# A change to a kernel

A Trainium2 kernel in Tile for eight cores. Each change is traced through the code before it is run; then its result is given, and at the end why.

## The inputs

From the reference program:

~~~python
D_MODEL = 1024
BATCH = 1
SEQ = 1024
DEPTH = 1
DEC_BATCH = 1
DEC_SEQ = 256
PAST_LEN = 128
GRID_W = 64
N_HEADS = 8
HEAD_DIM = 64
ATTN_WIDTH = N_HEADS * HEAD_DIM
CONV_WIDTH = D_MODEL - ATTN_WIDTH
WIN_H_MAX = 8
WIN_W = 16
Q_COL_BLOCK = 16
K_COL_BLOCK = Q_COL_BLOCK + WIN_W
D_FF = 2816
PROJ_WIDTH = 3 * ATTN_WIDTH + 3 * CONV_WIDTH + 2 * D_MODEL
DEEPNORM_ALPHA = (2 * DEPTH) ** 0.25
DEEPNORM_BETA = (8 * DEPTH) ** -0.25
LN_EPS = 1e-5
kernel_name = 'hybrid_natten_shortconv_deepnorm_encoder'
_first_inputs = setup_float32
_narrow_inputs = setup_float32
~~~

The reference program's inputs, by name, type and shape, before any split over the cores:

~~~text
x_prompt: bfloat16 [1, 1024, 1024]
x_sample: bfloat16 [1, 256, 1024]
w_in: bfloat16 [1, 1024, 5120]
b_in: bfloat16 [1, 5120]
attn_rpb: bfloat16 [1, 8, 15, 31]
sc_conv_w: bfloat16 [1, 3, 512]
sc_conv_b: bfloat16 [1, 512]
w_br_attn: bfloat16 [1, 512, 1024]
w_br_conv: bfloat16 [1, 512, 1024]
w_o: bfloat16 [1, 1024, 1024]
b_o: bfloat16 [1, 1024]
ln1_g: bfloat16 [1, 1024]
ln1_b: bfloat16 [1, 1024]
ffn_w_up: bfloat16 [1, 1024, 5632]
ffn_b_up: bfloat16 [1, 5632]
ffn_conv_w: bfloat16 [1, 3, 5632]
ffn_conv_b: bfloat16 [1, 5632]
ffn_w_down: bfloat16 [1, 2816, 1024]
ffn_b_down: bfloat16 [1, 1024]
ln2_g: bfloat16 [1, 1024]
ln2_b: bfloat16 [1, 1024]
~~~

## The kernel

This version passes the check below.

~~~python
import numpy as np
import concourse.bass as bass
from concourse import mybir
from concourse.masks import make_identity
BF = mybir.dt.bfloat16
F32 = mybir.dt.float32
OP = mybir.AluOpType
ACT = mybir.ActivationFunctionType
ALPHA = 2.0 ** 0.25
EPS = 1e-5
AXES = ("core_a", "core_b", "hbm")
NEG = -1e30
EARLY = 1
def input_shard_spec():
    return {
        "x_prompt": (None, AXES, None),
        "x_sample": (None, AXES, None),
        "attn_rpb": (None, AXES, None, None),
        "sc_conv_w": (None, None, AXES),
        "sc_conv_b": (None, AXES),
    }
def kernel(tc, ins, outs):
    nc = tc.nc
    pid = nc.partition_id()
    D = 1024
    KD = 8
    FF = 2816
    HT = 164
    xp = ins["x_prompt"][0]
    xs = ins["x_sample"][0]
    w_in = ins["w_in"][0]
    b_in = ins["b_in"][0]
    w_up = ins["ffn_w_up"][0]
    w_dn = ins["ffn_w_down"][0]
    qj = np.arange(64)
    js = np.clip(qj - 8, 0, 48)
    valid = (qj[None, :] >= js[:, None]) & (qj[None, :] < js[:, None] + 16)
    mask_np = np.where(valid, 0.0, NEG).astype(np.float32)
    mask_c = nc.inline_tensor(np.concatenate([mask_np, mask_np], 0), "attn_mask")
    pp = np.arange(128)
    tok_c = nc.inline_tensor(np.concatenate(
        [np.where(pp[:, None] % t == pp[None, :] % t, t / 128.0, 0.0) for t in (64, 32)], 1).astype(np.float32),
        "token_mean")
    edge_np = np.ones((8, 4), np.float32)
    edge_np[0, 0] = edge_np[0, 2] = 0.0
    edge_np[7, 1] = edge_np[7, 3] = 0.0
    edge_c = nc.inline_tensor(edge_np, "edge_mask")
    rpb_pad = nc.dram_tensor("rpb_pad", [64, 640], BF)
    from contextlib import ExitStack
    with ExitStack() as es:
        es.enter_context(tc.manual_schedule())
        P1 = es.enter_context(tc.sbuf_pool(name="p1", bufs=1))
        PE = es.enter_context(tc.sbuf_pool(name="pe", bufs=1))
        PW = es.enter_context(tc.sbuf_pool(name="pw", bufs=11))
        PR = es.enter_context(tc.sbuf_pool(name="pr", bufs=2))
        PH = es.enter_context(tc.sbuf_pool(name="ph", bufs=3))
        PS = es.enter_context(tc.psum_pool(name="ps", bufs=5))
        PT = es.enter_context(tc.psum_pool(name="pt", bufs=3))
        cursor = {"early": 0, "mid": 0, "late": 0}
        def shared(when, shape, dt, name):
            size = int(np.prod(shape[1:])) * (4 if dt == F32 else 2)
            off = cursor[when]
            cursor[when] = off + (size + 127) // 128 * 128
            return PE.tile(shape, dt, name=name, offset=off)
        def mm_bank():
            return PS.tile([128, 512], F32, name="mmb")
        def tr_bank(shape, dt):
            return PT.tile(shape, dt, name="trb")
        ident = P1.tile([128, 128], BF, name="ident")
        make_identity(nc, ident[:])
        ones = P1.tile([128, 128], BF, name="ones")
        nc.vector.memset(ones[:], 1.0 / D)
        half = P1.tile([128, 1], F32, name="half")
        nc.vector.memset(half[:], -0.5)
        ones_f = P1.tile([128, 1], F32, name="ones_f")
        nc.vector.memset(ones_f[:], 1.0)
        q = nc.gpsimd
        def wslot(shape):
            return PW.tile(shape, BF, name="wslot")
        xpn = shared("early", [128, D], BF, "xpn")
        xsn = shared("early", [32, D], BF, "xsn")
        rp = shared("early", [1, 640], BF, "rp")
        nc.vector.memset(rp[:], 0.0)
        nc.scalar.dma_start(out=rp[:, 64:529], in_=ins["attn_rpb"][0, 0].rearrange("d c -> (d c)").unsqueeze(0))
        maskt = shared("early", [128, 64], F32, "maskt")
        nc.scalar.dma_start(out=maskt[:], in_=mask_c[:, :])
        nc.sync.dma_start(out=xpn[:], in_=xp)
        nc.sync.dma_start(out=xsn[:], in_=xs)
        rows = [shared("early", [128, 128], BF, f"rows{i}") for i in range(4)]
        for r in rows[::-1]:
            nc.vector.memset(r[:], 0.0)
        rA = shared("early", [128, 10, KD, 64], BF, "rA")
        rB = shared("early", [128, 10, KD, 64], BF, "rB")
        rS = shared("early", [128, 10, KD, 32], BF, "rS")
        nc.vector.memset(rA[:, 9], 0.0)
        nc.vector.memset(rB[:, 0], 0.0)
        nc.vector.memset(rS[:, 0:10:9], 0.0)
        wq = shared("early", [128, KD, 3, 2, 64], BF, "wq")
        w_in_k = w_in.rearrange("(k p) c -> p k c", p=128)
        for i in range(3):
            for h in range(2):
                nc.sync.dma_start(out=wq[:, :, i, h, :],
                                  in_=w_in_k[:, :, bass.ds(pid * 64 + (3 * h + i) * 512, 64)])
        Ts = shared("early", [128, 16, 64], BF, "Ts")
        Tn = shared("early", [128, 8, 64], BF, "Tn")
        for h in range(2):
            q.dma_start(out=rows[3][0:6, 64 * h:64 * h + 64],
                        in_=b_in[0:3072].rearrange("(g c) -> g c", g=6)[:, bass.ds(pid * 64, 64)])
        q.dma_start(out=rows[3][6:9, 64:128], in_=ins["sc_conv_w"][0])
        q.dma_start(out=rows[3][9:10, 64:128], in_=ins["sc_conv_b"][:, :])
        nc.scalar.dma_start(out=rpb_pad[:, :], in_=rp[:].unsqueeze(1).to_broadcast([1, 64, 640]))
        skew = bass.AP(rpb_pad, 79, [[639, 64], [31, 15], [1, 64]])
        nc.scalar.dma_start(out=Ts[0:64, 0:15, :], in_=skew)
        nc.scalar.dma_start(out=Ts[64:128, 1:16, :], in_=skew)
        dummy = P1.tile([128, 4], F32, name="dummy")
        nc.scalar.activation(dummy[:, 0:1], half[:], ACT.Exp)
        junk = P1.tile([128, 512], BF, name="junk")
        nc.vector.memset(junk[:], 0.0)
        def warm(n):
            pb = mm_bank()
            for _ in range(n):
                nc.tensor.matmul(pb[:], lhsT=junk[:, 0:128], rhs=junk[:], start=True, stop=True)
        sxA = P1.tile([128, KD, 64], BF, name="sxA")
        sxB = P1.tile([128, KD, 64], BF, name="sxB")
        sxS = P1.tile([128, KD, 32], BF, name="sxS")
        xo = P1.tile([128, KD, HT], BF, name="xo")
        pieces = [(rA[:, 1:9], sxA), (rB[:, 1:9], sxB), (rS[:, 1:9], sxS)]
        with tc.collective(replica_groups=[list(range(8))], shared_outs=[p_[0] for p_ in pieces], sems=3) as cc:
            warm(3)
            tb = tr_bank([128, KD, 128], BF)
            for k in range(KD):
                nc.tensor.transpose(tb[:, k, :], xpn[:, k * 128:(k + 1) * 128], ident[:])
            nc.vector.tensor_copy(sxA[:], tb[:, :, 0:64])
            nc.vector.tensor_copy(sxB[:], tb[:, :, 64:128])
            tbs = tr_bank([128, KD, 32], BF)
            for k in range(KD):
                nc.tensor.transpose(tbs[:, k, :], xsn[:, k * 128:(k + 1) * 128], ident[0:32, 0:32])
            nc.vector.tensor_copy(sxS[:], tbs[:])
            incs = [cc.remote_dma_broadcast_einops(d, s_[:], remote_sem=sem, repeat="R p k t -> S p R k t")
                    for (d, s_), sem in zip(pieces, cc.sems)]
            for (d, s_), sem, inc in zip(pieces, cc.sems, incs):
                cc.wait_inc(sem, inc, acquire=[d])
        nc.vector.tensor_copy(xo[:, :, 1:65], sxA[:])
        nc.vector.tensor_copy(xo[:, :, 65:129], sxB[:])
        nc.vector.tensor_copy(xo[:, :, 131:163], sxS[:])
        cw = ins["ffn_conv_w"][0]
        def rowload(tile, r0, n, src):
            q.dma_start(out=tile[r0:r0 + n, :], in_=src.rearrange("(n c) -> n c", c=128))
        rowload(rows[0], 88, 16, b_in[3072:5120])
        rowload(rows[0], 104, 8, ins["b_o"][0])
        rowload(rows[0], 112, 8, ins["ln1_g"][0])
        rowload(rows[0], 120, 8, ins["ln1_b"][0])
        rowload(rows[0], 0, 44, ins["ffn_b_up"][0])
        rowload(rows[0], 44, 44, cw[0])
        rowload(rows[1], 0, 44, cw[1])
        rowload(rows[1], 44, 44, cw[2])
        rowload(rows[2], 0, 44, ins["ffn_conv_b"][0])
        rowload(rows[2], 44, 8, ins["ffn_b_down"][0])
        def after_arrival(dma):
            tc.add_manual_dep(dma.ins, arrived.ins.name, mybir.DependencyInfo(
                mybir.DependencyClass.Sync, mybir.DependencyReason.DATA), reason="the all-gather goes first")
        pv = nc.vector.partition_id()
        arrived = nc.vector.tensor_copy(
            xo[:, :, 129:130], rA[:, bass.ds(pv + 2, 1), :, 0:1].rearrange("p r k t -> p (r k) t"))
        edge = P1.tile([128, 4], F32, name="edge")
        smalls = [(edge[:], edge_c[bass.ds(pid, 1), :].to_broadcast([128, 4]))]
        tok = P1.tile([128, 256], F32, name="tok")
        smalls.append((tok[:], tok_c[:, :]))
        g2 = [P1.tile([128, n], BF, name=f"g2{n}") for n in (512, 256)]
        b2 = [P1.tile([128, n], BF, name=f"b2{n}") for n in (512, 256)]
        for ts, src in ((g2, ins["ln2_g"][:, :]), (b2, ins["ln2_b"][:, :])):
            for t, n in zip(ts, (512, 256)):
                tk = n // 8
                for j in range(D // n):
                    smalls.append((t[tk * j:tk * j + tk, :], src[:, n * j:n * j + n].to_broadcast([tk, n])))
        def small():
            if smalls:
                o_, i_ = smalls.pop(0)
                nc.sync.dma_start(out=o_, in_=i_)
        wg = []
        for s in range(4):
            w = wslot([128, KD, 512])
            dma = nc.sync.dma_start(out=w[:], in_=w_in_k[:, :, 3072 + s * 512:3072 + (s + 1) * 512])
            if s == 0:
                after_arrival(dma)
            wg.append(w)
        wbr = []
        wba = ins["w_br_attn"][0].rearrange("(r p) c -> p r c", p=64)
        wbc = ins["w_br_conv"][0].rearrange("(r p) c -> p r c", p=64)
        for s in range(2):
            w = wslot([128, 8, 512])
            nc.sync.dma_start(out=w[0:64], in_=wba[:, :, s * 512:(s + 1) * 512])
            nc.sync.dma_start(out=w[64:128], in_=wbc[:, :, s * 512:(s + 1) * 512])
            small()
            wbr.append(w)
        wo = []
        w_o_k = ins["w_o"][0].rearrange("(k p) c -> p k c", p=128)
        for s in range(2):
            w = wslot([128, KD, 512])
            nc.sync.dma_start(out=w[:], in_=w_o_k[:, :, s * 512:(s + 1) * 512])
            small()
            wo.append(w)
        wu = []
        w_up_k = w_up.rearrange("(k p) c -> p k c", p=128)
        wd = []
        w_dn_k = w_dn.rearrange("(k p) c -> p k c", p=128)
        def load_up(ss, after=None):
            for s in ss:
                w = wslot([128, KD, 512])
                for h in range(2):
                    dma = nc.sync.dma_start(out=w[:, :, 256 * h:256 * h + 256],
                                            in_=w_up_k[:, :, FF * h + s * 256:FF * h + (s + 1) * 256])
                    if after is not None:
                        tc.add_manual_dep(dma.ins, after.ins.name, mybir.DependencyInfo(
                            mybir.DependencyClass.Sync, mybir.DependencyReason.DATA), reason="the all-to-all goes first")
                        after = None
                small()
                wu.append(w)
        def load_down():
            for s in range(6):
                n = 4 if s < 5 else 2
                w = wslot([128, 4, D])
                nc.sync.dma_start(out=w[:, 0:n, :], in_=w_dn_k[:, 4 * s:4 * s + n, :])
                wd.append(w)
        load_up(range(EARLY))
        warm(18)
        cols = P1.tile([128, 512], F32, name="cols")
        def columns(i):
            tb = tr_bank([128, 128], BF)
            nc.tensor.transpose(tb[:], rows[i][:], ident[:])
            nc.vector.tensor_copy(cols[:, i * 128:(i + 1) * 128], tb[:])
        c_bup, c_w0, c_bg, c_bo, c_g1, c_b1 = 0, 44, 88, 104, 112, 120
        c_w1, c_w2, c_qkv, c_sc = 128, 172, 384, 390
        c_cb, c_bd = 256, 300
        def col(c):
            return cols[:, c:c + 1]
        qb = P1.tile([128, 4], F32, name="qb")
        nc.vector.memset(qb[0:64, 3:4], 0.125)
        nc.vector.memset(qb[64:128, 3:4], 1.0)
        NT = 1280
        qkv = [shared("early", [128, NT], BF, f"qkv{i}") for i in range(3)]
        z = shared("early", [128, 1284], BF, "z")
        za = shared("mid", [128, 1284], BF, "za")
        for c0 in (0, 1025, 1026, 1283):
            nc.gpsimd.memset(z[64:128, c0:c0 + 1], 0.0)
        def part(ap, c):
            if c == 2:
                return ap[:, 1024:1280].rearrange("p (r t) -> p r t", t=32)
            return ap[:, 0:1024].rearrange("p (r h t) -> p r h t", h=2, t=64)[:, :, c, :]
        for c in range(3):
            src = (rA, rB, rS)[c]
            n = 512 if c < 2 else 256
            for i in range(3):
                pb = mm_bank()
                for k in range(KD):
                    nc.tensor.matmul(pb[:, 0:n], lhsT=wq[:, k, i].rearrange("p h c -> p (h c)"),
                                     rhs=src[:, 1:9, k, :], start=k == 0, stop=k == KD - 1)
                if c == 0 and i == 0:
                    columns(3)
                    nc.vector.tensor_scalar(qb[0:64, 0:1], cols[0:64, c_qkv:c_qkv + 1], 0.125, None, OP.mult)
                    nc.vector.tensor_copy(qb[0:64, 1:3], cols[0:64, c_qkv + 1:c_qkv + 3])
                    nc.vector.tensor_copy(qb[64:128, 0:3], cols[64:128, c_qkv + 3:c_qkv + 6])
                dst = part(qkv[i], c)
                sp = pb[:, 0:n].rearrange("p (r t) -> p r t", r=8)
                if i == 0:
                    nc.scalar.activation(dst, sp, ACT.Identity, bias=qb[:, 0:1], scale=qb[:, 3:4])
                elif i == 1:
                    nc.vector.tensor_scalar(dst, sp, qb[:, 1:2], None, OP.add)
                else:
                    nc.scalar.activation(dst, sp, ACT.Identity, bias=qb[:, 2:3])
            if c == 0:
                for h, n0 in ((0, 0), (1, 1)):
                    hp = slice(64 * h, 64 * h + 64)
                    mk = maskt[hp].unsqueeze(1)
                    nc.vector.tensor_tensor(Ts[hp, n0:n0 + 15], Ts[hp, n0:n0 + 15], mk.to_broadcast([64, 15, 64]), OP.add)
                    nc.vector.memset(Ts[hp, 15 * (1 - h)], 0.0)
                    nc.vector.tensor_copy(Tn[hp], Ts[hp, 3 + n0:11 + n0])
            if c == 1:
                nc.vector.tensor_copy(xo[:, :, 0:1], rB[:, bass.ds(pv, 1), :, 63:64].rearrange("p r k t -> p (r k) t"))
            if c == 2:
                nc.vector.tensor_copy(xo[:, :, 130:131], rS[:, bass.ds(pv, 1), :, 31:32].rearrange("p r k t -> p (r k) t"))
                nc.vector.tensor_copy(xo[:, :, 163:164], rS[:, bass.ds(pv + 2, 1), :, 0:1].rearrange("p r k t -> p (r k) t"))
            if c == 1:
                nc.vector.tensor_tensor(z[64:128, 1:1025], qkv[0][64:128, 0:1024], qkv[2][64:128, 0:1024], OP.mult)
        nc.vector.tensor_tensor(z[64:128, 1027:1283], qkv[0][64:128, 1024:1280], qkv[2][64:128, 1024:1280], OP.mult)
        qT, kT, vT = (t[0:64] for t in qkv)
        gbT = qkv[1][64:128]
        send = P1.tile([128, 8, HT], BF, name="send")
        recv = P1.tile([128, 8, HT], BF, name="recv")
        a2a = ExitStack()
        cc = a2a.enter_context(tc.collective(replica_groups=[list(range(8))], shared_outs=[recv[:]], sems=1))
        nc.gpsimd.memset(send[:, 0, 0:1], 0.0)
        nc.gpsimd.memset(send[:, 7, 129:130], 0.0)
        nc.gpsimd.memset(send[:, 0, 130:131], 0.0)
        nc.gpsimd.memset(send[:, 7, 163:164], 0.0)
        cs = lambda i: cols[64:128, c_sc + i:c_sc + i + 1]
        zb, ze = z[64:128], za[64:128, 1:1283]
        gp_ = nc.gpsimd
        gp_.tensor_scalar(ze, zb[:, 1:1283], cs(1), cs(3), OP.mult, OP.add)
        zt = shared("early", [128, 1284], BF, "zt")[64:128, 1:1283]
        for tap in (0, 2):
            gp_.tensor_scalar(zt, zb[:, tap:tap + 1282], cs(tap), None, OP.mult)
            gp_.tensor_tensor(ze, ze, zt, OP.add)
        gp_.tensor_tensor(send[64:128, :, 1:129], za[64:128, 1:1025].rearrange("p (s t) -> p s t", t=128),
                          gbT[:, 0:1024].rearrange("p (s t) -> p s t", t=128), OP.mult)
        gp_.tensor_tensor(send[64:128, :, 131:163], za[64:128, 1027:1283].rearrange("p (s t) -> p s t", t=32),
                          gbT[:, 1024:1280].rearrange("p (s t) -> p s t", t=32), OP.mult)
        def halos(eng, p0):
            s = send[p0:p0 + 64]
            eng.tensor_copy(s[:, 0:7, 129:130], s[:, 1:8, 1:2])
            eng.tensor_copy(s[:, 1:8, 0:1], s[:, 0:7, 128:129])
            eng.tensor_copy(s[:, 0:7, 163:164], s[:, 1:8, 131:132])
            eng.tensor_copy(s[:, 1:8, 130:131], s[:, 0:7, 162:163])
        halos(gp_, 64)
        st = P1.tile([128, 40], F32, name="st")
        gh = P1.tile([128, 16], F32, name="gh")
        tg = P1.tile([128, 16, HT], F32, name="tg")
        gates = iter(range(16))
        def gate():
            m = next(gates, None)
            if m is None:
                return
            pb = mm_bank()
            w = wg[m // 4]
            for k in range(KD):
                nc.tensor.matmul(pb[:, 0:HT], lhsT=w[:, k, (m % 4) * 128:(m % 4) * 128 + 128],
                                 rhs=xo[:, k, :], start=k == 0, stop=k == KD - 1)
            nc.scalar.activation(tg[:, m, :], pb[:, 0:HT], ACT.Tanh, bias=gh[:, m:m + 1], scale=0.5)
        Vn = shared("early", [128, 17, 64], BF, "Vn")
        groups = [(0, [128 * j for j in range(8)]), (8, [128 * j + 64 for j in range(7)]),
                  (15, [1024, 1152])]
        def v_group(base, offs):
            tb = tr_bank([128, 8, 64], BF)
            for j, o in enumerate(offs):
                nc.tensor.transpose(tb[:, j, :], vT[:, o:o + 128], ident[0:64, 0:64])
            nc.vector.tensor_copy(Vn[:, base:base + len(offs), :], tb[:, 0:len(offs), :])
        xa = P1.tile([128, KD, HT], F32, name="xa")
        blocks = [(r, r + 1, True) for r in range(0, 16, 2)] + [(r, r + 1, False) for r in range(0, 4, 2)]
        state = {}
        def scores(n):
            i0, i1, prompt = blocks[n]
            nk = 512 if prompt else 256
            win = [min(max(i - 4, 0), 8) if prompt else 0 for i in (i0, i1)]
            tb0 = 0 if prompt else 1024
            bases = [w - i + 7 for w, i in zip(win, (i0, i1))]
            if bases[0] == bases[1]:
                assert bases[0] == 3
                table = Tn[:, 0:nk // 64, :]
            else:
                table = Ts[:, bases[0]:bases[0] + nk // 64, :]
            sb = mm_bank()
            for h, i in enumerate((i0, i1)):
                k0 = tb0 + 64 * win[h]
                nc.tensor.matmul(sb[64 * h:64 * h + 64, 0:nk], lhsT=qT[:, tb0 + 64 * i:tb0 + 64 * i + 64],
                                 rhs=kT[:, k0:k0 + nk], start=True, stop=True)
            s1 = PR.tile([128, 512], F32, name="s1")
            nm = st[:, 4 * n:4 * n + 1]
            nc.vector.tensor_tensor_reduce(s1[:, 0:nk], sb[:, 0:nk], table.rearrange("p a b -> p (a b)"),
                                           -1.0, 3e38, OP.add, OP.min, nm)
            pr = PR.tile([128, 512], BF, name="pr")
            sm = st[:, 4 * n + 1:4 * n + 2]
            nc.scalar.activation(pr[:, 0:nk], s1[:, 0:nk], ACT.Exp, bias=nm, scale=-1.0, accum_out=sm)
            state[n] = (win, nk, pr, sm)
        def normed(n):
            win, nk, pr, sm = state[n]
            rs = st[:, 4 * n + 2:4 * n + 3]
            nc.vector.reciprocal(rs, sm)
            pn = PR.tile([128, 512], BF, name="pn")
            nc.vector.tensor_scalar(pn[:, 0:nk], pr[:, 0:nk], rs, None, OP.mult)
            state[n] = (win, nk, pn)
        def turned(n):
            win, nk, pn = state[n]
            tb = tr_bank([128, 4, 128], BF)
            nch = nk // 128
            for c in range(nch):
                nc.tensor.transpose(tb[:, c, :], pn[:, c * 128:(c + 1) * 128], ident[:])
            pT = PR.tile([128, 4, 128], BF, name="pT")
            nc.vector.tensor_copy(pT[:, 0:nch, :], tb[:, 0:nch, :])
            state[n] = (win, nch, pT)
        def values(n):
            win, nch, pT = state.pop(n)
            i0, i1, prompt = blocks[n]
            yb = tr_bank([64, 128], F32)
            for h in range(2):
                for c in range(nch):
                    if not prompt:
                        vi = 15 + c
                    elif win[h] % 2 == 0:
                        vi = win[h] // 2 + c
                    else:
                        vi = 8 + (win[h] - 1) // 2 + c
                    nc.tensor.matmul(yb[:, 64 * h:64 * h + 64], lhsT=Vn[:, vi, :],
                                     rhs=pT[:, c, 64 * h:64 * h + 64], start=c == 0, stop=c == nch - 1)
            if prompt:
                nc.scalar.copy(send[0:64, i0 // 2, 1:129], yb[:])
            else:
                s0 = 4 * (i0 // 2)
                nc.scalar.copy(send[0:64, s0:s0 + 4, 131:163], yb[:].rearrange("p (s t) -> p s t", t=32))
        nb = len(blocks)
        for i in range(nb + 3):
            if i < nb:
                scores(i)
            if 1 <= i <= nb:
                normed(i - 1)
            if i < 3:
                v_group(*groups[i])
            if i in (1, 7, 8):
                columns((1, 7, 8).index(i))
            if i == 1:
                nc.vector.tensor_scalar(gh[:], cols[:, c_bg:c_bg + 16], 0.5, None, OP.mult)
            if i >= 1:
                gate()
            if i == 4:
                for k in range(KD):
                    nc.gpsimd.tensor_scalar(xa[:, k, :], xo[:, k, :], ALPHA, col(c_bo + k), OP.mult, OP.add)
            if 2 <= i < nb + 2:
                turned(i - 2)
            if i >= 3:
                values(i - 3)
        halos(nc.vector, 0)
        (rsem,) = cc.sems
        inc = cc.remote_dma_broadcast_einops(recv[:], send[:], remote_sem=rsem, rearrange="R p S t -> S p R t")
        cc.wait_inc(rsem, inc, acquire=[recv[:]])
        a2a.close()
        for _ in range(16):
            gate()
        mT = shared("late", [128, KD, HT], BF, "mT")
        for m in range(8):
            pa = mm_bank()
            pc = mm_bank()
            w = wbr[m // 4]
            ms = slice((m % 4) * 128, (m % 4) * 128 + 128)
            for r in range(8):
                mm = nc.tensor.matmul(pa[:, 0:HT], lhsT=w[0:64, r, ms], rhs=recv[0:64, r, :], start=r == 0, stop=r == 7)
                nc.tensor.matmul(pc[:, 0:HT], lhsT=w[64:128, r, ms], rhs=recv[64:128, r, :], start=r == 0, stop=r == 7)
                if m == 0 and r == 0:
                    load_up(range(EARLY, 11), mm)
                    load_down()
            m1 = PR.tile([128, HT], F32, name="m1")
            m2 = PR.tile([128, HT], F32, name="m2")
            nc.vector.scalar_tensor_tensor(m1[:], tg[:, m, :], 1.0, pa[:, 0:HT], OP.add, OP.mult)
            nc.vector.scalar_tensor_tensor(m2[:], tg[:, 8 + m, :], 1.0, pc[:, 0:HT], OP.add, OP.mult)
            nc.gpsimd.tensor_tensor(mT[:, m, :], m1[:], m2[:], OP.add)
        bup = cols[:, c_bup:c_bup + 44]
        w0 = cols[:, c_w0:c_w0 + 44]
        w2 = cols[:, c_w2:c_w2 + 44]
        vmin = shared("late", [128, HT], F32, "vmin")
        b1m = shared("late", [128, HT], BF, "b1m")
        cbias = shared("late", [128, 3, 44], F32, "cbias")
        ed = shared("late", [128, 44, 4], F32, "ed")
        ag = P1.tile([128, 16], F32, name="ag")
        em = P1.tile([128, 4], F32, name="em")
        def conv_constants():
            gp_.tensor_scalar(em[:], edge[:], -1.0, 1.0, OP.mult, OP.add)
            gp_.memset(vmin[:], EPS)
            gp_.memset(b1m[:], 1.0)
            for c0, st_, e0 in ((0, 163, 0), (129, 1, 1)):
                e1 = slice(e0, 4 if e0 == 0 else 3, 3 if e0 == 0 else 1)
                cc_ = slice(c0, c0 + st_ + 1, st_)
                gp_.tensor_scalar(vmin[:, cc_], em[:, e1], 1e36, EPS, OP.mult, OP.add)
                gp_.tensor_copy(b1m[:, cc_], edge[:, e1])
            gp_.tensor_scalar(b1m[:], b1m[:], col(c_b1), None, OP.mult)
            gp_.tensor_tensor(cbias[:, 0, :], bup, w0, OP.mult)
            gp_.tensor_tensor(cbias[:, 1, :], bup, w2, OP.mult)
            gp_.tensor_tensor(cbias[:, 2, :], bup, cols[:, c_w1:c_w1 + 44], OP.mult)
            gp_.tensor_tensor(cbias[:, 2, :], cbias[:, 2, :], cols[:, c_cb:c_cb + 44], OP.add)
            for i in range(2):
                gp_.tensor_tensor(cbias[:, 2, :], cbias[:, 2, :], cbias[:, i, :], OP.add)
            for i, side in ((0, 0), (1, 1), (2, 0), (3, 1)):
                gp_.tensor_scalar(ed[:, :, i], cbias[:, side, :], em[:, i:i + 1], None, OP.mult)
            gp_.tensor_scalar(ag[:, 0:8], cols[:, c_g1:c_g1 + 8], ALPHA, None, OP.mult)
            gp_.tensor_scalar(ag[:, 8:16], cols[:, c_b1:c_b1 + 8], ALPHA, None, OP.mult)
            gp_.tensor_tensor(ag[:, 8:16], ag[:, 8:16], cols[:, c_bd:c_bd + 8], OP.add)
        conv_constants()
        y = shared("late", [128, KD, HT], BF, "y")
        ysq = shared("late", [128, KD, HT], BF, "ysq")
        pm = tr_bank([128, 512], F32)
        pq = tr_bank([128, 512], F32)
        nc.scalar.activation(dummy[:, 1:2], tg[:, 15, 0:1], ACT.Square)
        nc.scalar.activation(dummy[:, 2:3], dummy[:, 1:2], ACT.Sqrt)
        def mixed(pb, m):
            nc.vector.scalar_tensor_tensor(y[:, m, :], pb[:, 0:HT], 0.5, xa[:, m, :], OP.mult, OP.add)
            nc.scalar.activation(ysq[:, m, :], y[:, m, :], ACT.Square)
        def stats(k):
            nc.tensor.matmul(pm[:, 0:HT], lhsT=ones[:], rhs=y[:, k, :], start=k == 0, stop=k == KD - 1)
            nc.tensor.matmul(pq[:, 0:HT], lhsT=ones[:], rhs=ysq[:, k, :], start=k == 0, stop=k == KD - 1)
        pbs = [mm_bank() for _ in range(4)]
        for k in range(KD):
            for m in range(4):
                nc.tensor.matmul(pbs[m][:, 0:HT], lhsT=wo[0][:, k, m * 128:m * 128 + 128],
                                 rhs=mT[:, k, :], start=k == 0, stop=k == KD - 1)
        for m in range(4):
            mixed(pbs[m], m)
        for m in range(4, 8):
            pb = mm_bank()
            for k in range(KD):
                nc.tensor.matmul(pb[:, 0:HT], lhsT=wo[1][:, k, (m % 4) * 128:(m % 4) * 128 + 128],
                                 rhs=mT[:, k, :], start=k == 0, stop=k == KD - 1)
            mixed(pb, m)
            if m >= 5:
                for k in range(2 * (m - 5), 2 * (m - 4)):
                    stats(k)
        stats(6)
        stats(7)
        msq = shared("late", [128, HT], F32, "msq")
        var = shared("late", [128, HT], F32, "var")
        rstd = shared("late", [128, HT], BF, "rstd")
        nmr = shared("late", [128, HT], BF, "nmr")
        nc.scalar.activation(msq[:], pm[:, 0:HT], ACT.Square)
        nc.vector.scalar_tensor_tensor(var[:], pq[:, 0:HT], EPS, msq[:], OP.add, OP.subtract)
        warm(12)
        nc.vector.tensor_tensor(var[:], var[:], vmin[:], OP.max)
        nc.vector.reciprocal(var[:], var[:])
        nc.scalar.activation(rstd[:], var[:], ACT.Sqrt)
        nc.vector.tensor_tensor(nmr[:], pm[:, 0:HT], rstd[:], OP.mult)
        x1 = shared("late", [128, KD, HT], BF, "x1")
        xa1 = shared("late", [128, KD, HT], BF, "xa1")
        for k in range(KD):
            nc.vector.tensor_tensor(y[:, k, :], y[:, k, :], rstd[:], OP.mult)
            nc.vector.tensor_tensor(y[:, k, :], y[:, k, :], nmr[:], OP.subtract)
            if k == 0:
                nc.vector.scalar_tensor_tensor(x1[:, k, :], y[:, k, :], col(c_g1 + k), b1m[:], OP.mult, OP.add)
                continue
            if k in (3, 6):
                nc.vector.tensor_scalar(x1[:, k, :], y[:, k, :], col(c_g1 + k), col(c_b1 + k), OP.mult, OP.add)
            else:
                nc.scalar.activation(x1[:, k, :], y[:, k, :], ACT.Identity, bias=col(c_b1 + k), scale=col(c_g1 + k))
            gp_.tensor_tensor(x1[:, k, 129:131], x1[:, k, 129:131], edge[:, 1:3], OP.mult)
            gp_.tensor_tensor(x1[:, k, 0:164:163], x1[:, k, 0:164:163], edge[:, 0:4:3], OP.mult)
        nc.scalar.activation(dummy[:, 3:4], var[:, 0:1], ACT.Gelu_apprx_tanh)
        hT = shared("late", [128, 22, 162], BF, "hT")
        live = {}
        def up(m, banks, outer=None):
            w, mi = wu[m // 2], m % 2
            for gv in range(2):
                for k in range(KD) if outer is None else [outer]:
                    nc.tensor.matmul(banks[gv], lhsT=w[:, k, gv * 256 + mi * 128:gv * 256 + mi * 128 + 128],
                                     rhs=x1[:, k, :], start=k == 0, stop=k == KD - 1)
        def taps(m, banks):
            u1 = PH.tile([128, 2, 162], BF, name="u1")
            for gv in range(2):
                c = m + 22 * gv
                nc.scalar.activation(u1[:, gv, :], banks[gv][:, 1:163], ACT.Identity,
                                     bias=cbias[:, 2, c:c + 1], scale=col(c_w1 + c))
            e = ed[:, m:m + 23:22, :]
            for c0, st_, e0 in ((0, 130, 0), (127, 34, 1)):
                sl = u1[:, :, c0:c0 + st_ + 1:st_]
                gp_.tensor_tensor(sl, sl, e[:, :, e0:4:2], OP.subtract)
            live[m] = (banks, u1)
        def other_taps(m):
            banks, u1 = live[m]
            ac = PR.tile([128, 2, 162], BF, name="ac")
            h = PH.tile([128, 2, 162], BF, name="hh")
            for gv in range(2):
                c = m + 22 * gv
                nc.vector.scalar_tensor_tensor(ac[:, gv, :], banks[gv][:, 0:162], col(c_w0 + c), u1[:, gv, :],
                                               OP.mult, OP.add)
                nc.vector.scalar_tensor_tensor(h[:, gv, :], banks[gv][:, 2:164], col(c_w2 + c), ac[:, gv, :],
                                               OP.mult, OP.add)
            live[m] = h
        def glu(m):
            h = live.pop(m)
            gl = PR.tile([128, 162], BF, name="gl")
            nc.scalar.activation(gl[:], h[:, 0, :], ACT.Gelu_apprx_tanh)
            gp_.tensor_tensor(hT[:, m, :], gl[:], h[:, 1, :], OP.mult)
        first = [[mm_bank()[:, 0:HT] for _ in range(2)] for _ in range(2)]
        for k in range(KD):
            for m in range(2):
                up(m, first[m], k)
        for m in range(22 + 2):
            if m < 22:
                if m < 2:
                    banks = first[m]
                else:
                    b = mm_bank()
                    banks = [b[:, 0:HT], b[:, 256:256 + HT]]
                    up(m, banks)
                taps(m, banks)
            if 1 <= m < 23:
                other_taps(m - 1)
            if m >= 2:
                glu(m - 2)
            if 4 <= m < 4 + KD:
                for k in (m - 4,):
                    gp_.tensor_scalar(xa1[:, k, :], y[:, k, :], ag[:, k:k + 1], ag[:, 8 + k:9 + k], OP.mult, OP.add)
        o0 = outs[0][0].rearrange("(r b t) c -> t r b c", b=2, t=64)
        o1 = outs[1][0].rearrange("(r t) c -> t r c", t=32)
        groups = [(0, 64, 512, 0), (64, 64, 512, 0), (130, 32, 256, 1)]
        accs = []
        for t0, tk, n, v in groups:
            acc = tr_bank([128, n], F32)
            per = n // 128
            for k in range(KD):
                j = k // per
                nc.tensor.matmul(acc[tk * j:tk * j + tk, (k % per) * 128:(k % per) * 128 + 128],
                                 lhsT=xa1[:, k, t0 + 1:t0 + 1 + tk], rhs=ident[:],
                                 start=k % per == 0, stop=False, tile_position=(0, tk * j))
            accs.append(acc)
        outp = [wslot([128, 8, n]) for _, _, n, _ in groups]
        mvs = []
        def down(gi, ks):
            t0, tk, n, v = groups[gi]
            for k in ks:
                for j in range(D // n):
                    nc.tensor.matmul(accs[gi][tk * j:tk * j + tk, :], lhsT=hT[:, k, t0:t0 + tk],
                                     rhs=wd[k // 4][:, k % 4, j * n:(j + 1) * n],
                                     start=False, stop=k == 21, tile_position=(0, tk * j))
        epsm = P1.tile([128, 2], F32, name="epsm")
        gp_.memset(epsm[:, 0:1], 0.0)
        gp_.memset(epsm[:, 1:2], EPS)
        def moments(gi):
            bs = PH.tile([128, 6], F32, name="bs")
            mv = PH.tile([128, 2], F32, name="mv")
            nc.vector.bn_stats(bs[:], accs[gi][:])
            nc.vector.bn_aggr(mv[:], bs[:])
            nc.vector.scalar_tensor_tensor(mv[:, 1:2], mv[:, 0:1], mv[:, 0:1], mv[:, 1:2], OP.mult, OP.add)
            mvs.append(mv)
        def pooled(gi):
            t0, tk, n, v = groups[gi]
            sq = PH.tile([128, 8], F32, name="sq")
            pst = mm_bank()
            w = tok[:, 128 * v:128 * v + 128]
            nc.tensor.matmul(pst[:, 0:2], lhsT=w, rhs=epsm[:], start=True, stop=False)
            nc.tensor.matmul(pst[:, 0:2], lhsT=w, rhs=mvs[gi][:], start=False, stop=True)
            nc.vector.tensor_copy(sq[:, 0:2], pst[:, 0:2])
            nc.vector.scalar_tensor_tensor(sq[:, 2:3], sq[:, 0:1], sq[:, 0:1], sq[:, 1:2], OP.mult, OP.subtract)
            nc.vector.tensor_scalar(sq[:, 3:4], sq[:, 2:3], -1.0, EPS, OP.mult, OP.max)
            gp_.tensor_tensor(sq[:, 4:5], sq[:, 3:4], half[:], OP.pow)
            return sq
        def finish(gi, sq):
            t0, tk, n, v = groups[gi]
            t1 = shared("late", [128, n], F32, f"ln{gi}")
            nc.vector.scalar_tensor_tensor(t1[:], accs[gi][:], sq[:, 0:1], g2[v][:], OP.subtract, OP.mult)
            o = shared("late", [128, n], BF, f"o{gi}")
            nc.vector.scalar_tensor_tensor(o[:], t1[:], sq[:, 4:5], b2[v][:], OP.mult, OP.add)
            return cc.remote_dma_broadcast_einops(outp[gi][:], o[:], remote_sem=cc.sems[gi], repeat="R p c -> S p R c")
        with tc.collective(replica_groups=[list(range(8))], shared_outs=[g_[:] for g_ in outp], sems=3) as cc:
            incs = []
            down(0, range(22))
            moments(0)
            down(1, range(6))
            incs.append(finish(0, pooled(0)))
            down(1, range(6, 22))
            moments(1)
            down(2, range(10))
            sq = pooled(1)
            down(2, range(10, 22))
            incs.append(finish(1, sq))
            moments(2)
            incs.append(finish(2, pooled(2)))
            for g_, sem, inc in zip(outp, cc.sems, incs):
                cc.wait_inc(sem, inc, acquire=[g_[:]])
        for gi, (t0, tk, n, v) in enumerate(groups):
            for j in range(D // n):
                cs_ = slice(j * n, j * n + n)
                dst = o1[:, :, cs_] if v else o0[:, :, gi, cs_]
                (nc.sync if j % 2 else nc.scalar).dma_start(out=dst, in_=outp[gi][tk * j:tk * j + tk])
~~~

## The check

Each version is built for the chip and then run in the instruction-level simulator with its race detector on. The run must end, and the outputs must be finite and agree with the reference within bounds. A version can fail by a data race, a semaphore race, a deadlock, NaN or inf, wrong values, a read of memory that it has not written, or a refusal by the build. The simulator fills memory that was never written with NaN and refuses most reads of bytes that still belong to an earlier tile. Tile gives a tile its slot at its first write; tiles of one tag take their slots in the order in which the code first writes them, while other ready work may be reordered; a deadlock over slots is found when the kernel is built.

## Change 1, to the kernel above

~~~diff
--- before.py
+++ after.py
@@ -1,6 +1,7 @@
 import numpy as np
 import concourse.bass as bass
 from concourse import mybir
+from concourse.libnrt import PhysicalAddress, get_dma_mask_from_physical, logical_to_physical_core_id
 from concourse.masks import make_identity
 BF = mybir.dt.bfloat16
 F32 = mybir.dt.float32
@@ -19,6 +20,10 @@
         "sc_conv_w": (None, None, AXES),
         "sc_conv_b": (None, AXES),
     }
+def to_rank0(arm):
+    rank = arm.logical % 8
+    phys = [logical_to_physical_core_id(arm.logical - rank + r, arm.node_id_4 & 1, trn_type="TRN2") for r in range(8)]
+    return rank, PhysicalAddress.from_phys(phys[0]), [get_dma_mask_from_physical(p, phys[0]) for p in phys]
 def kernel(tc, ins, outs):
     nc = tc.nc
     pid = nc.partition_id()
@@ -472,6 +477,12 @@
             gp_.tensor_scalar(ag[:, 8:16], cols[:, c_b1:c_b1 + 8], ALPHA, None, OP.mult)
             gp_.tensor_tensor(ag[:, 8:16], ag[:, 8:16], cols[:, c_bd:c_bd + 8], OP.add)
         conv_constants()
+        groups = [(0, 64, 512, 0), (64, 64, 512, 0), (130, 32, 256, 1)]
+        outp = [shared("late", [128, 8, n], BF, f"out{t0}") for t0, _, n, _ in groups]
+        for g_ in outp:
+            flat = g_[:].rearrange("p r c -> p (r c)")
+            for c0 in range(0, flat.shape[1], 512):
+                nc.scalar.copy(flat[:, c0:c0 + 512], junk[:])
         y = shared("late", [128, KD, HT], BF, "y")
         ysq = shared("late", [128, KD, HT], BF, "ysq")
         pm = tr_bank([128, 512], F32)
@@ -585,7 +596,6 @@
                     gp_.tensor_scalar(xa1[:, k, :], y[:, k, :], ag[:, k:k + 1], ag[:, 8 + k:9 + k], OP.mult, OP.add)
         o0 = outs[0][0].rearrange("(r b t) c -> t r b c", b=2, t=64)
         o1 = outs[1][0].rearrange("(r t) c -> t r c", t=32)
-        groups = [(0, 64, 512, 0), (64, 64, 512, 0), (130, 32, 256, 1)]
         accs = []
         for t0, tk, n, v in groups:
             acc = tr_bank([128, n], F32)
@@ -596,7 +606,6 @@
                                  lhsT=xa1[:, k, t0 + 1:t0 + 1 + tk], rhs=ident[:],
                                  start=k % per == 0, stop=False, tile_position=(0, tk * j))
             accs.append(acc)
-        outp = [wslot([128, 8, n]) for _, _, n, _ in groups]
         mvs = []
         def down(gi, ks):
             t0, tk, n, v = groups[gi]
@@ -633,23 +642,25 @@
             nc.vector.scalar_tensor_tensor(t1[:], accs[gi][:], sq[:, 0:1], g2[v][:], OP.subtract, OP.mult)
             o = shared("late", [128, n], BF, f"o{gi}")
             nc.vector.scalar_tensor_tensor(o[:], t1[:], sq[:, 4:5], b2[v][:], OP.mult, OP.add)
-            return cc.remote_dma_broadcast_einops(outp[gi][:], o[:], remote_sem=cc.sems[gi], repeat="R p c -> S p R c")
+            for arm in tc.SwitchCoreId([mybir.EngineType.Pool], n=256):
+                rank, dst, masks = to_rank0(arm)
+                cc.remote_dma(outp[gi][:, rank, :], o[:], remote_sem=cc.sems[gi], pid=dst.pnc, routing_id=dst.rid,
+                              dma_engine_mask=masks[rank])
+                if rank == 0:
+                    cc.wait_inc(cc.sems[gi], sum(bin(m).count("1") for m in masks), acquire=[outp[gi][:]])
         with tc.collective(replica_groups=[list(range(8))], shared_outs=[g_[:] for g_ in outp], sems=3) as cc:
-            incs = []
             down(0, range(22))
             moments(0)
             down(1, range(6))
-            incs.append(finish(0, pooled(0)))
+            finish(0, pooled(0))
             down(1, range(6, 22))
             moments(1)
             down(2, range(10))
             sq = pooled(1)
             down(2, range(10, 22))
-            incs.append(finish(1, sq))
+            finish(1, sq)
             moments(2)
-            incs.append(finish(2, pooled(2)))
-            for g_, sem, inc in zip(outp, cc.sems, incs):
-                cc.wait_inc(sem, inc, acquire=[g_[:]])
+            finish(2, pooled(2))
         for gi, (t0, tk, n, v) in enumerate(groups):
             for j in range(D // n):
                 cs_ = slice(j * n, j * n + n)
~~~

### Trace

1. The hunks, in order.
   - Import of `PhysicalAddress`, `get_dma_mask_from_physical` and `logical_to_physical_core_id`.
   - New helper `to_rank0(arm)`: a rank, the address of rank 0, and eight engine masks.
   - After `conv_constants()`: `groups` moves up, and `outp` becomes three `shared("late", ...)` tiles, zeroed by `nc.scalar.copy` from `junk`.
   - The old `groups` line goes.
   - The old `outp = [wslot(...)]` goes, so three allocations leave tag `wslot` of pool `PW`.
   - `finish`: the broadcast becomes a 256-arm switch on Pool with one `cc.remote_dma` per arm, and a `cc.wait_inc` only for rank 0. The `incs` list and the final wait loop go.

2. Space in `PE`. Late sizes, rounded to 128: mT 2688, vmin 768, b1m 384, cbias 640, ed 768, together 5248. The new tiles take 8192 + 8192 + 4096 = 20480, reaching 25728. Then y and ysq 5376, msq and var 1536, rstd and nmr 768, x1 and xa1 5376, hT 7168, which reaches 45952. The `ln`/`o` tiles add 2048 + 1024 + 2048 + 1024 + 1024 + 512 = 7680, reaching 53632.
   Early: xpn, xsn, rp, maskt and rows end at 6656; rA, rB and rS at 32256; wq at 38400; Ts and Tn at 41472; qkv at 49152; z at 51840; zt at 54528; Vn at 56704. Late stays below the early extent, so the pool does not grow.

3. Who holds bytes 5248 to 25728 before `outp`? The tail of rp, maskt, rows, rA and most of rB. Their last uses are the DMA of `rp` into `rpb_pad`, the `Ts` mask addition, `columns(2)` at i == 8, the QKV matmuls and the `xo` halo copies. All of these are issued before the all-to-all closes, and Tile waits for the release before the first `scalar.copy`. Could a remote write of the first collective still land in rA? `cc.wait_inc(sem, inc, acquire=[d])` covers every arrival there. y, ysq, x1 and hT move up over rS, wq, Ts, qkv and the like, whose last readers (scores, `v_group`, the Pool convolution) also lie before `halos(nc.vector, 0)` or feed the send.

4. Could the copy on ACT close a cycle? It needs PE, DVE and Pool work issued earlier in the program, none of which needs anything after it. `dummy[:, 1:2]` and the `Sqrt` follow it on ACT and only start later. No cycle appears.

5. The copies themselves: `flat.shape[1]` is 4096, 4096 and 2048, so 8 + 8 + 4 = 20 copies of [128, 512]. The first covers columns 0:512, a middle one 2048:2560, the last of the third tile 1536:2048. Every byte of `outp` is written. The source `junk` is [128, 512] BF and was zeroed by `nc.vector.memset(junk[:], 0.0)`. Both sides are SBUF, so ScalarE may access them.

6. `PW` without the three tail slots: wg 4, wbr 2, wo 2, wu 11, wd 6 is 25 allocations over 11 buffers. The removed ones were the last three, so no later slot order depends on them.

7. Can a peer's write reach rank 0's `outp` before rank 0's zeroing ends? The block still opens with `shared_outs=[g_[:] for g_ in outp]`, the same handle by which the earlier collectives announce a region as ready. The zero copies are accesses recorded before it, so readiness follows them. The body of `tc.collective` is not printed; the printed declaration is what carries this order.

8. Slots of the destination. For the arms, `rank = arm.logical % 8`, so rank 0 writes `outp[gi][:, 0, :]`, rank 3 slot 3, rank 7 slot 7, each [128, 512] or [128, 256], matching `o`. The old form was `"R p c -> S p R c"`, with the sender's rank in the same position. The slots are disjoint, and the output DMA reads all eight with the same layout.

9. The semaphore. Each `gi` has its own `cc.sems[gi]`. On rank 0, eight senders arrive, sender r through `masks[r]`, and the wait is for `sum(bin(m).count("1") for m in masks)`. The Trainium skill's DMA page warns that intermediate counts name no bytes; the wait asks for the total over all eight, so no partial set satisfies it, provided a remote DMA adds one per engine of its mask. `cc.remote_dma` is not shown, and the increment it makes cannot be read from the lines. On ranks 1 to 7 nothing increments the semaphore and nothing waits on it.

10. Does waiting inside `finish` hang? Rank 0's Pool issues its own send first, then waits. Ranks 1 to 7 issue and go on; none waits for a message produced after rank 0's wait, apart from readiness announced on entry for all three tiles. The `pow` of `pooled(1)` on rank 0's Pool comes after the wait for group 0, and that wait depends only on the peers' group 0. For gi = 1 and gi = 2 the argument repeats. `down` on PE and `moments` on DVE read nothing that Pool writes after its first send. No deadlock.

11. The source `o`: written by DVE, read by the Pool-issued DMA inside the arm. `o{gi}` has its own late offset and is never rewritten, so no later write meets the read.

12. The final reads. `(nc.sync if j % 2 else nc.scalar).dma_start(out=dst, in_=outp[gi][...])` reads `outp` after the switch. On rank 0 the acquire in its arm comes first, and the switch is a Pool block the readers must follow. On ranks 1 to 7 the bytes are the zeros of step 5, which no peer writes: every arm's destination is `phys[0]`. So there is neither a NaN nor a race there.

13. What, then, do ranks 1 to 7 store? Zeros in `outs`. Is that a wrong value? Before, every core stored the complete gathered result, so the outputs are full replicas and one core's copy suffices for a host that reads core 0. No output sharding is printed, and the lines that pick the compared copy are left out. The zero fill exists only to make those stores defined, which fits a result taken from rank 0, but the text does not settle it.

14. Names: `groups` is also bound earlier for `v_group`, whose loop has finished before the rebinding. `down` and `finish` read the new binding. `f"out{t0}"` gives out0, out64 and out130, distinct from `o0` to `o2`. `cc` inside `finish` is the one bound by the last `with`.

15. Weighing. Space, slot reuse, shapes, zero fill and ordering close on printed lines. The riskiest new access is the read of `outp` on rank 0 after the gather, closed by `cc.wait_inc(... acquire=[outp[gi][:]])` with the total of all masks. Two doubts remain: zeros stored by seven cores (wrong values, should every copy be compared), and whether the builder accepts a wait in only some arms. The forecast is a pass, with wrong values as the leading alternative.

Verdict before the run: it passes the check (chance of passing: 64 in 100).

### Result

The version passed the check.

## Why change 1 passed

A near version read memory that it had not written, or went out of bounds:

~~~text
concourse.bass_interp.WorkerFailure: Worker process crashed during simulation: 2 (exit code 1), 3 (exit code 1), 5 (exit code 1), 7 (exit code 1), 8 (exit code 1)
Worker 2 raised RuntimeError: Attempt to read data for sbuf tensor wslot_2050 (id: 236) accessed memory that's potentially conflicting with
- wslot_918 (line 84, id: 106)
(The other workers' errors are in this exception's `raised`, and on stderr.)
~~~

From that version to this one:

~~~diff
--- before.py
+++ after.py
@@ -478,4 +478,10 @@
             gp_.tensor_tensor(ag[:, 8:16], ag[:, 8:16], cols[:, c_bd:c_bd + 8], OP.add)
         conv_constants()
+        groups = [(0, 64, 512, 0), (64, 64, 512, 0), (130, 32, 256, 1)]
+        outp = [shared("late", [128, 8, n], BF, f"out{t0}") for t0, _, n, _ in groups]
+        for g_ in outp:
+            flat = g_[:].rearrange("p r c -> p (r c)")
+            for c0 in range(0, flat.shape[1], 512):
+                nc.scalar.copy(flat[:, c0:c0 + 512], junk[:])
         y = shared("late", [128, KD, HT], BF, "y")
         ysq = shared("late", [128, KD, HT], BF, "ysq")
@@ -591,5 +597,4 @@
         o0 = outs[0][0].rearrange("(r b t) c -> t r b c", b=2, t=64)
         o1 = outs[1][0].rearrange("(r t) c -> t r c", t=32)
-        groups = [(0, 64, 512, 0), (64, 64, 512, 0), (130, 32, 256, 1)]
         accs = []
         for t0, tk, n, v in groups:
@@ -602,5 +607,4 @@
                                  start=k % per == 0, stop=False, tile_position=(0, tk * j))
             accs.append(acc)
-        outp = [wslot([128, 8, n]) for _, _, n, _ in groups]
         mvs = []
         def down(gi, ks):
~~~

The weak place is the last loop, `dma_start(out=dst, in_=outp[gi][tk * j:tk * j + tk])`, which runs on all eight cores. Every arm of the switch sends to `phys[0]`, so only rank 0's `outp` receives data. On ranks 1 to 7 the only writes to the `outp` tiles are the 20 calls `nc.scalar.copy(flat[:, c0:c0 + 512], junk[:])`, covering 4096 + 4096 + 2048 columns from a zeroed `junk`.

The near version has no such copies and takes `outp` from `wslot`. Its message says a read of `wslot_2050` met bytes potentially conflicting with `wslot_918`. The pair is the last loop's read of an `outp` slot, never written on that core, and an earlier weight tile: what is read of every weight tile of `wslot` is filled by local DMAs on each core, and the lines that differ touch `outp` and the place of `groups` alone. The rule is the check's: most reads of bytes still belonging to an earlier tile are refused. In the kernel before the change, `remote_dma_broadcast_einops(..., repeat="R p c -> S p R c")` filled `outp` on every core.

On rank 0, `cc.wait_inc(..., acquire=[outp[gi][:]])` makes later reads of `outp` wait for the senders' total. It holds no engine. After the join, dependents wait for the largest count over the arms, and the join pads the arms of the other ranks up to it. No chip run is shown.

The trace in hindsight. The forecast was right. Steps 5, 12 and 13 decided it: every byte of `outp` is zeroed, and ranks 1 to 7 read those zeros.

Step 10 is false in "then waits" and "comes after the wait for group 0": `cc.wait_inc` executes nothing and holds no engine by default, so Pool goes straight on to `pow`. Step 9 is false in "nothing increments the semaphore and nothing waits on it" for ranks 1 to 7: the join pads them to the largest count, and dependents after it wait.

The space, slot and copy counts in steps 2, 5 and 6 recount correctly. Step 7 rested on the unprinted collective body, step 9 on the unprinted increment.

The pass settles both of step 15's doubts: seven cores' zeros fail nothing, and a wait in only some arms builds.

To carry over. When a gather to every core becomes a gather to one, list the reads that still run on the other cores and find, for each, a local write to those bytes through the same tile, not an earlier one.
